# A change to a kernel

A Trainium2 kernel in raw Bass. Each change is traced through the code before it is run; then its result is given, and at the end why.

## The inputs

From the reference program:

~~~python
D_MODEL = 2048
BATCH = 1
SEQ = 256
DEPTH = 1
POOL_WINDOWS = (2, 4, 8, 16)
POOL_GROUPS = 4
POOL_WIDTH = D_MODEL // 2
POOL_GROUP_DIM = POOL_WIDTH // POOL_GROUPS
GLA_HEADS = 4
GLA_KEY_DIM = D_MODEL // 2
GLA_VALUE_DIM = D_MODEL
GLA_HEAD_K = GLA_KEY_DIM // GLA_HEADS
GLA_HEAD_V = GLA_VALUE_DIM // GLA_HEADS
GLA_GATE_RANK = 16
GLA_GATE_TAU = 16.0
GLA_CHUNK = 64
D_FF = -(-8 * D_MODEL // (3 * 256)) * 256
N_BRANCHES = 2
EPS = 1e-6
IN_SIZES = (POOL_WIDTH, GLA_KEY_DIM, GLA_KEY_DIM, GLA_VALUE_DIM, GLA_GATE_RANK, GLA_VALUE_DIM, N_BRANCHES * D_MODEL)
D_IN = sum(IN_SIZES)
DEPTH_2 = 2
MEM_TOKENS = 256
ROPE_THETA = 10000.0
Q_BLOCK = 128
MLA_HEADS = D_MODEL // 256
QK_NOPE_DIM = 128
QK_ROPE_DIM = 64
QK_HEAD_DIM = QK_NOPE_DIM + QK_ROPE_DIM
V_HEAD_DIM = 128
Q_LORA_RANK = D_MODEL // 4
KV_LORA_RANK = D_MODEL // 8
MLA_WIDTH = MLA_HEADS * V_HEAD_DIM
CONV_WIDTH = D_MODEL // 4
CONV_K = 3
MEM_HEADS = 4
MEM_HEAD_DIM = D_MODEL // 16
def setup_inputs(seed=0):
    out = dict(first_inputs(seed))
    for name, value in second_inputs(seed + 1).items():
        if name != "x":
            out[name + "_2"] = value
    return out
def setup_inputs(seed=0):
    import zlib
    import numpy as np
    out = dict(_drawn_inputs(seed))
    spreads = {}
    factors = {'b_branch_gates': 8.0,
     'q_norm_g_2': 8.0,
     'kv_norm_g_2': 8.0,
     'mem_norm_g_2': 8.0,
     'post_norm_g_2': 3.627}
    for name, (base, spread) in spreads.items():
        noise = np.random.default_rng([zlib.crc32(name.encode()), seed]).standard_normal(out[name].shape)
        drawn = base * np.exp(spread * noise) if base else spread * noise
        out[name] = __import__('jax').numpy.asarray(drawn.astype(out[name].dtype))
    for name, factor in factors.items():
        out[name] = (out[name] * factor).astype(out[name].dtype)
    return out
~~~

## The kernel

This version passes the check below. Parts that the changes do not touch are left out, as marked.

~~~python
from contextlib import ExitStack
import numpy as np
import concourse.bass as bass
from concourse import mybir
F32 = mybir.dt.float32
F32R = mybir.dt.float32r
I32 = mybir.dt.int32
ACT = mybir.ActivationFunctionType
ALU = mybir.AluOpType
AX = mybir.AxisListType
T = 256
DM = 2048
# ... lines 13 to 67 left out
def weight_groups(a):
# ... lines 69 to 109 left out
    for l in range(2):
# ... lines 111 to 115 left out
        def ukv(j):
            add(f"ukv{l}{j}", "kvT", w_kv, 512 * j, kts=range(2), ev=("d", 1))
# ... lines 118 to 126 left out
        ukv(0)
        gt(1)
        uq(2)
        ukv(1)
        gt(2)
        uq(3)
        ukv(2)
        add(f"gc{l}", "xT3", w_i, 1344, ev=("a", 2))
        ukv(3)
        add(f"xi{l}", "xT3", w_i, 1856)
        add(f"gb{l}_", "xT3", w_i, 832)
        for c in range(4):
            add(f"o{l}{c}", "yT", w_o, 512 * c, kts=KO, ev=("a" if (l, c) == (0, 3) else "d", 2))
# ... lines 140 to 144 left out
        self.first, self.end, self.evac, self.slabs, self.slab_at = {}, {}, {}, [], []
# ... lines 146 to 192 left out
ROUNDS = ((56, 60, 63, 69), (70, 74, 77, 81), (96, 100, 103, 107), (118, 122, 125, 129), (140, 144, 147, 151),
# ... lines 194 to 196 left out
SEMAPHORES = """mm hi lo ev_a ev_d nh sq st_r st_v rstd scl sq0 warm xsq xrd xss msq mrd mss hT_h hT_l pool_m wp_h wp_l dT_h dT paT_h paT_l gu g_h la_m la_d la_a zq zo d_zq d_zo
qk_c sc_m g_c sd sc_e e_m lev_m dg v_h at_d a_h av_m on_d oT_h oT_l sig mix_d mx_r mix_t mix_h mix_l mem_h mem_l rp rp_a xr xt_t
xt_h xt_l mk_t mk_c f_t f_h f_l fs_d sc mx ex rl pt_t pt_c pv ys yt_t y_h y_l ql_t ql_h ql_l kv_t kv_h kv_l kp_t kp_c qm_t
# ... lines 200 to 204 left out
    def wait_ge(self, sem, value):
        if self.seen.get(id(sem), 0) < value:
            self.seen[id(sem)] = value
            self.engine.wait_ge(sem, value)
class Memory:
    pass
def buffers(nc, ctx):
    m = Memory()
    base = 1152
    def at(name, shape, off, dt=F32):
        return nc.alloc_sbuf_tensor_at(name, shape, dt, offset=base + int(off * 1024))
# ... lines 216 to 219 left out
    m.pb = {i: ctx.enter_context(nc.psum_tensor(f"pb{i}", [128, 512], F32)) for i in (4, 5, 6, 7)}
# ... lines 221 to 277 left out
    m.facc = at("facc", [128, 2, DM], RC + 16)
    m.FST = [at(f"fst{i}", [128, 2, 512], RC + 32 + 4 * i) for i in range(2)]
    m.fT = [halves("fT0", 12, RA, RA + 12), halves("fT1", 12, RC + 40, RC + 52)]
    m.BC2 = at("BC2", [128, DM], RA + 24)
    m.xT3 = halves("xT3", 16, RB, RB + 16)
    m.turned = at("turned", [128, 4, T], 4.5)
    m.squares = [at("sqq", [128, 4, 4, 2, 32], 8), at("sqo", [128, 4, 4, 2, 32], 214.5)]
    m.across = at("across", [128, 4, 4, 2, 32], 218.5)
    m.yT = halves("yT", 16, RA, RA + 16)
    m.qlT = halves("qlT", 4, RA + 8, RA + 24)
    m.kvT = halves("kvT", 2, RA + 6, RA + 22)
    m.qT = [halves(f"qT{i}", 2, RC + 16 + 4 * i, RC + 18 + 4 * i) for i in range(2)]
    m.qTr = [halves(f"qTr{i}", 1, RC + 24 + 2 * i, RC + 25 + 2 * i) for i in range(2)]
    m.kT = [halves(f"kT{i}", 2, RC + 28 + 4 * i, RC + 30 + 4 * i) for i in range(2)]
    m.qmT = halves("qmT", 4, RC + 28, RC + 32)
    m.mkS = halves("mkS", 4, RC + 36, RC + 40)
# ... lines 294 to 301 stand in the diff
    m.rtmp = [at(f"rt{i}", [128, 2, 2, 32], 220 + 0.5 * i) for i in range(4)]
    m.cosT = at("cosT", [128, 2, 32], 222)
    m.sinT = at("sinT", [128, 2, 32], 222.25)
    m.invf = at("invf", [128, 32], 222.5)
    m.posi = at("posi", [128, 2], 222.625, I32)
    m.WO2 = at("WO2", [128, 2, DM], RC + 16)
    m.BC3 = at("BC3", [128, DM], RC + 36)
    m.uT = [at(f"uT{l}", [128, 4, T], 200 + 8 * l) for l in range(2)]
    m.cT = [at(f"cT{l}", [128, 4, T], 204 + 8 * l) for l in range(2)]
    m.acts = {"hT": m.hT, "paT": m.paT, "mixT": m.mixT, "memT": m.memT, "x2T": m.x2T, "fT0": m.fT[0], "fT1": m.fT[1],
              "xT3": m.xT3, "qlT": m.qlT, "kvT": m.kvT, "yT": m.yT}
    used = [0]
    def stat(n):
        used[0] += n
        return m.st[:, used[0] - n:used[0]]
    m.neg_half, m.pf, m.ones, m.first = stat(2), stat(2), stat(1), stat(1)
# ... lines 318 to 320 left out
    m.three = stat(2)
# ... lines 322 to 343 left out
def part(c):
    return slice(c * 512, (c + 1) * 512)
def piece(k):
    return next(i for i, (_, end) in enumerate(PIECES) if k < end)
def ready(p, act, k, layer):
    if act in ("hT", "x2T", "xT3"):
        n = {"hT": 0, "x2T": 0, "xT3": 16 * (layer + 1)}[act]
        return ("hT_l" if act == "hT" else "xt_l"), n + k + 1
    if act in ("paT", "oT"):
        return act + "_l", k + 1
    if act == "mixT":
        return "mix_l", k // 2 + 1
    if act in ("memT", "memA", "memB"):
        return "mem_l", k // 4 + 1 if act == "memT" else {"memA": 4, "memB": 20}[act] + k + 1
    if act in ("qlT", "kvT"):
        return act[:2] + "_l", (4 if act == "qlT" else 2) * layer + k + 1
# ... lines 360 to 366 stand in the diff
    x_in = a["x"].rearrange("b (h p) d -> p (b h) d", p=128)
    def load(j):
        g, kts, _ = p.slabs[j]
        r = m.raw[j % NRAW][:, 0:len(kts) * g.n].rearrange("p (k n) -> p k n", n=g.n)
        o = 0
        for ap, n in g.cols:
            if j >= NRAW:
                w.wait_ge(s["lo"], p.split[j - NRAW])
            e.dma_start(r[:, :, o:o + n], ap[kts[0] * 128:(kts[-1] + 1) * 128, :].rearrange("(k p) n -> p k n", p=128)
                        ).then_inc(s[f"raw{j % NRAW}"], 16)
            o += n
    def load_x(i):
        k = slice(*PIECES[i])
        e.dma_start(m.xT[:, k, :], a["xT"][:, k, :]).then_inc(s[f"d_t{i}"], 16)
    def spread(dst, src):
        e.dma_start(dst[:, :], src.broadcast_to([128, DM])).then_inc(s["d_bc"], 16)
    def memory_again(n):
        for c in range(4):
# ... lines 385 to 391 stand in the diff
                w.wait_ge(s["f_l"], 22)
            e.dma_start(m.memS[n][c % 2][:, :, :], a["memT"][:, 4 * c:4 * c + 4, :]).then_inc(s[f"d_m{c}"], 16)
    def across(src, sem, at0, waits):
        for a in range(4):
            for r in range(4):
                if r % 2 == 0:
                    yield at0 + 2 * a + r // 2
                for sm, value in waits:
                    w.wait_ge(s[sm], value)
                e.dma_start(m.across[32 * r:32 * r + 32, a, :, :, :], src[32 * a:32 * a + 32, r, :, :, :]
                            ).then_inc(s[sem], 16)
    def background():
        yield 9
        e.dma_start(m.poolM[:, :, :, :].rearrange("p a g t -> p (a g t)"), cpool).then_inc(s["d_pm"], 16)
        yield 13
        e.dma_start(m.wpool[:, :, :], a["w_pool"][0].rearrange("g (c p) d -> p (g c) d", p=128)).then_inc(s["d_wp"], 16)
# ... lines 408 to 433 left out
        w.wait_ge(s["mm"], p.end["ya3"])
# ... lines 435 to 441 left out
        for c in range(4):
            yield 483 + 3 * c
            w.wait_ge(s["mm"], p.end["yb3"])
# ... lines 445 to 450 left out
        w.wait_ge(s["mm"], p.end["mv0"])
        spread(m.BC2, a["norm_ffn_post"])
        yield from memory_again(0)
        for l in range(2):
            yield p.first[f"ql{l}"] + ROUNDS[5][2] + 2
# ... lines 456 to 521 left out
def tensor_program(nc, s, m, p):
# ... lines 523 to 525 left out
    bank = {}
    def free(b):
        if b in bank:
            w.wait_ge(s[bank[b][0]], bank[b][1])
    def turn(b, j, src):
        w.wait_ge(s["d_id"], 16)
        for half in range(2):
            o = j * T + half * 128
            ins = e.transpose(pb[b][:, o:o + 128], src[half], ident[:, :])
        return ins
    def turn_pair(b, src, f0):
        for j in range(2):
            ins = turn(b, j, [src[:, half, (f0 + j) * 128:(f0 + j + 1) * 128] for half in range(2)])
        return ins
    def row_sums(at0, src, sem, value, done, stat):
        yield at0
# ... lines 542 to 544 left out
        for half in range(2):
            ins = e.matmul(pb[5][:, half:half + 1], src[:, half * 128:half * 128 + 128], m.ones, start=True, stop=True)
        ins.then_inc(s[done], 1)
        bank[5] = ("st_v", RS[stat])
    def pool(c):
        for i in range(2):
# ... lines 551 to 555 left out
            for f in range(2):
# ... lines 557 to 559 left out
                ins = e.matmul(pb[4 + i][:, o + 128:o + T], late, win[:, 1, 128:T], start=False, stop=True,
                               skip_group_check=True)
            ins.then_inc(s["pool_m"], 1)
        for i in range(2):
# ... lines 564 to 567 left out
            for f in range(2):
                o, cols = pb[4 + i][:, f * T:(f + 1) * T], slice(f * 128, (f + 1) * 128)
                for h in range(2):
# ... lines 571 to 573 left out
                    ins = e.matmul(o, wh[:, cols], dl, start=False, stop=(h == 1))
            ins.then_inc(s["pool_m"], 1)
            bank[4 + i] = ("paT_l", 2 * j + 2)
    def decay():
        for i in range(4):
# ... lines 579 to 586 left out
            bank[b] = ("la_d", 3 * i + 1)
    def head(h):
        V, E = m.HV[h], m.E
        at0 = p.end[f"v{h}"]
        yield at0 + 2
# ... lines 592 to 594 left out
        for half in range(2):
            for ft in range(2):
                c0, o = h * 256 + ft * 128, half * 256 + ft * 128
                ins = e.matmul(pb[4][:, o:o + 128], m.la[:, half, c0:c0 + 128], m.cM[:, half * 128:half * 128 + 128],
                               start=True, stop=True)
        ins.then_inc(s["sc_m"], 1)
        bank[4] = ("g_c", 2 * h + 1)
        for i in range(2):
            yield at0 + 22 + i
            free(4 + i)
            w.wait_ge(s["e_m"], 16 * h + 16)
            for j in range(4):
                for ft in range(2):
                    ins = e.matmul(pb[4 + i][:, j * 128:j * 128 + 128], E[:, 4 * i + j, 0, ft, :], E[:, 4 * i + j, 1, ft, :],
                                   start=(ft == 0), stop=(ft == 1))
            ins.then_inc(s["lev_m"], 1)
            bank[4 + i] = ("at_d", 9 * h + 1 + 2 * i)
        yield at0 + 31
        w.wait_ge(s["at_d"], 9 * h + 9)
        w.wait_ge(s["ev_d"], p.evac[f"v{h}"])
        for half, of in ((0, ((0, 0),)), (1, ((2, 0), (1, 1)))):
            for i, (block, rows) in enumerate(of):
                for n, (x, y) in enumerate(((0, 0), (0, 1), (1, 0))):
                    ins = e.matmul(pb[4 + half][:, :], m.ATS[x][:, block, :], V[y][:, rows, :], start=(i == 0 and n == 0),
                                   stop=(block < 2 and n == 2))
            ins.then_inc(s["av_m"], 1)
        bank[4], bank[5] = ("on_d", 2 * h + 1), ("on_d", 2 * h + 2)
    def mix_turns():
        c = 3
        for i in range(2):
# ... lines 625 to 628 left out
            bank[6 + i] = ("mix_l", 2 * c + i + 1)
    def mk_turns(l):
        for i in range(2):
# ... lines 632 to 635 left out
            bank[6 + i] = ("mk_c", 2 * l + i + 1)
    def residual_turns(r, ats):
        for i in range(8):
# ... lines 639 to 643 left out
            bank[b] = ("xt_l", 16 * r + 2 * i + 2)
    def lat_turns(l, name, n, at0):
        S = m.S2[S2_OF[name]]
        for i in range(n):
            yield at0 + i
# ... lines 649 to 653 left out
            bank[6 + i] = (f"{name}_l", (l * n + i + 1) * 2)
    def attention(l, r, which):
        idx = 2 * (6 * l + r)
        if which == 0:
# ... lines 658 to 660 left out
            if r < 2:
# ... lines 662 to 664 left out
                for ln in range(2):
                    h = 2 * r + ln
                    for qh in range(2):
# ... lines 668 to 670 left out
                        ins = e.matmul(o, m.qmT[1][:, h, qs], m.mkS[0][:, h, :], start=False, stop=True)
                    ins.then_inc(s["sc"], 1)
            else:
# ... lines 674 to 676 left out
                w.wait_ge(s["ev_d"], p.evac[f"ukv{l}{r - 2}"])
                (qh_, ql_), (kh_, kl_) = m.qT[j], m.kT[j]
                for ln in range(2):
                    for qh in range(2):
# ... lines 681 to 685 left out
                        ins = e.matmul(o, m.qTr[j][ln][:, 0, qs], m.kpeT[1][:, 0, :], start=False, stop=True)
                    ins.then_inc(s["sc"], 1)
        if which == 1:
            for ln in range(2):
                free(6 + ln)
                w.wait_ge(s["ex"], 2 * (idx + ln) + 2)
                for kk in range(2):
                    ins = turn(6 + ln, kk, [m.P[ln][:, qh, kk * 128:kk * 128 + 128] for qh in range(2)])
                ins.then_inc(s["pt_t"], 1)
                bank[6 + ln] = ("pt_c", idx + ln + 1)
        if which == 2:
            for ln in range(2):
                h = 2 * r + ln if r < 2 else 2 * (r - 2) + ln
                w.wait_ge(s["pt_c"], idx + ln + 1)
                for qh in range(2):
                    for kk in range(2):
                        v = m.mv[l][:, kk, h * 128:h * 128 + 128] if r < 2 else m.vt[:, kk, h, :]
                        ins = e.matmul(pb[4 + ln][:, qh * 128:qh * 128 + 128], m.PT[ln][:, kk, qh * 128:qh * 128 + 128], v,
# ... lines 704 to 715 stand in the diff
        w.wait_ge(s["ev_a"], p.evac[f"uq{l}{j}"])
        for f in range(2):
            ins = turn(6, f, [S[:, half, f * 192:f * 192 + 128] for half in range(2)])
        ins.then_inc(s["uq_t"], 1)
        bank[6] = ("uq_l", 4 * l + j + 1)
    def uqr_turn(l, j):
        free(7)
        w.wait_ge(s["rp"], RP[f"uq{l}{j}"])
        turn(7, 0, [m.rope_o[:, half, :] for half in range(2)]).then_inc(s["uqr_t"], 1)
        bank[7] = ("uqr_l", 2 * (4 * l + j + 1))
    def layer(l):
        L = p.first[f"ql{l}"]
        yield from lat_turns(l, "ql", 2, L + 19)
        yield from lat_turns(l, "kv", 1, L + 39)
        yield L + 41
# ... lines 731 to 733 left out
        bank[7] = ("kp_l", l + 1)
        for i in range(2):
# ... lines 736 to 739 left out
            bank[6 + i] = ("qm_l", 2 * l + i + 1)
        for r in range(2):
            for which in range(4):
                yield L + ROUNDS[r][which]
                attention(l, r, which)
                if r == 1 and which == 0:
                    yield L + UQ_N[0]
                    uq_turn(l, 0)
                if r == 1 and which == 2:
# ... lines 749 to 754 left out
        for r in range(2, 6):
            for which in range(4):
                yield L + ROUNDS[r][which]
                attention(l, r, which)
# ... lines 759 to 764 left out
        for i in range(2):
# ... lines 766 to 769 left out
            bank[6 + i] = ("u_c", 2 * l + i + 1)
        for i in range(2):
# ... lines 772 to 775 left out
            bank[6 + i] = ("gbm", 2 * l + i + 1)
    def background():
# ... lines 778 to 787 left out
        for l in range(2):
# ... lines 789 to 791 left out
            yield from layer(l)
# ... lines 793 to 798 left out
    for i, g in enumerate(p.groups):
        acc = m.pm[i % 2]
        layer_of = int(g.name[2:3]) if g.act in ("xT3", "qlT", "kvT") and g.name[:2] != "uk" else 0
        if g.act in ("xT3", "qlT", "kvT", "yT"):
            layer_of = 1 if p.first[g.name] >= p.first["ql1"] else 0
        for k in g.kts:
# ... lines 805 to 816 left out
            elif g.act in ("fT0", "fT1"):
# ... lines 818 to 826 left out
            at0 = (n - p.slabs[j][2]) * g.n
            c = slice(at0, at0 + g.n)
            first, last = k == g.kts[0], k == g.kts[-1]
            if g.swap:
                o = acc[0:96, 0, 0:T]
                hs, ls = (x[:, 6 * at0:6 * at0 + 96] for x in (h, l))
                e.matmul(o, hs, ah[:, kk, :], start=first, stop=False)
                e.matmul(o, ls, ah[:, kk, :], start=False, stop=False)
                ins = e.matmul(o, hs, al[:, kk, :], start=False, stop=last)
            elif n == 0:
                for x, y, sem in ((ah, h, "hi"), (al, h, "hT_l"), (ah, l, "lo")):
                    w.wait_ge(s[sem], 1)
                    for half in range(2):
                        ins = e.matmul(acc[:, half, :], x[:, 0, half * 128:half * 128 + 128], y[:, c], start=(sem == "hi"),
                                       stop=False)
            elif g.name.startswith("ukv"):
                for b in range(2):
                    o, c = acc[:, 0, b * T:(b + 1) * T], slice(at0 + b * 128, at0 + b * 128 + 128)
# ... lines 845 to 847 left out
                c = slice(at0 + 256, at0 + 512)
                for half in range(2):
# ... lines 850 to 852 left out
                    ins = e.matmul(o, al[:, kk, t], h[:, c], start=False, stop=last, skip_group_check=True)
            else:
                for half in range(1 if g.name == LAST else 2):
# ... lines 856 to 859 left out
                    ins = e.matmul(o, al[:, kk, t], h[:, c], start=False, stop=last)
            if g.name != LAST:
                ins.then_inc(s["mm"], 1)
            elif last:
                ins.then_inc(s["half"], 1)
# ... lines 865 to 869 left out
    for i, k in enumerate(g.kts):
# ... lines 871 to 875 left out
        e.matmul(acc[:, 1, :], al[:, k, 128:T], h[:, c], start=False, stop=(k == g.kts[-1])).then_inc(s["mm"], 1)
def scalar_program(nc, s, m, xT, lead, p):
# ... lines 878 to 885 left out
    e.activation(m.first, m.ones, ACT.Copy).then_inc(s["sq0"], 1)
# ... lines 887 to 894 left out
    def view(b, n=2):
        return m.pb[b][:, 0:n * T].rearrange("p (n t) -> p n t", t=T)
    def heads_copied(h):
# ... lines 898 to 900 left out
        e.activation(m.HQ[h][:, :, :, :].rearrange("p h f (a t) -> p f h a t", a=4),
                     m.across[:, :, 0:2, :, :].rearrange("p a f h t -> p f h a t"), ACT.Copy).then_inc(s["qk_c"], 1)
        for half in range(2):
            e.activation(m.HK[h][:, 1 - half, :, :].rearrange("p f (a t) -> p f a t", a=4),
                         m.across[:, :, 2:4, half, :].rearrange("p a f t -> p f a t"), ACT.Copy).then_inc(s["qk_c"], 1)
    def high_across(h):
        for k in range(4):
            w.wait_ge(s["d_zo"], 256 * h + 256)
            e.activation(m.oT[h][0][:, k, :].rearrange("p (h a t) -> p h a t", h=2, a=4),
                         m.across[:, :, k, :, :].rearrange("p a h t -> p h a t"), ACT.Copy, scale=m.gcol("gla", k)
                         ).then_inc(s["oT_h"], 1)
    def high_gain(b, dst, k0, gname, g0, sem):
        w.wait_ge(s["d_gain"], 16)
        for j in range(2):
            e.activation(dst[:, k0 + j, :], view(b)[:, j, :], ACT.Copy, scale=m.gcol(gname, g0 + j)).then_inc(s[sem], 1)
    def taken(i, name, dst, func=ACT.Copy, scale=None, n=512):
        acc = m.pm[p.groups.index(p.g[name]) % 2]
        w.wait_ge(s["mm"], p.end[name])
        for half in range(2):
            e.activation(dst[:, half, 0:n], acc[:, half, 0:n], func, scale=m.rs[scale][:, half:half + 1]
                         ).then_inc(s["ev_a"], 1)
    def out_squares(name, key, c):
        acc = m.pm[p.groups.index(p.g[name]) % 2]
        w.wait_ge(s["mm"], p.end[name])
        for half in range(2):
            squares(acc[:, half, :], m.ssq[key][:, half * 4 + c:half * 4 + c + 1])
    def out_last(name, dst):
        acc = m.pm[p.groups.index(p.g[name]) % 2]
        for half in range(2):
            e.activation(dst[:, half, part(3)], acc[:, half, :], ACT.Copy).then_inc(s["ev_a"], 1)
    def attention(l, r, which):
        idx = 2 * (6 * l + r)
        if which == 0:
            for ln in range(2):
                nb, ls = m.lane[ln][1], m.lane[ln][2]
# ... lines 936 to 952 stand in the diff
                  "uq3": ("uq_t", 4 * l + 3)}[key]
        roped = {"uq0": f"kv{l}", "uq1": f"kv{l}", "uq2": f"uq{l}1", "uq3": f"uq{l}2"}[key]
        w.wait_ge(s["rstd"], RS[f"ql{l}"])
        w.wait_ge(s[before[0]], before[1])
        w.wait_ge(s["rp"], RP[roped])
        taken(0, f"uq{l}{j}", m.S2[S2_OF[key]], scale=f"ql{l}", n=384)
    def uq_copy(l, j):
        w.wait_ge(s["uq_t"], 4 * l + j + 1)
        if j >= 2:
            w.wait_ge(s["sc"], 12 * l + 2 * j + 2)
        e.activation(m.qT[j % 2][0][:, :, :], view(6), ACT.Copy).then_inc(s["uq_c"], 1)
    def uqr_copy(l, j):
        w.wait_ge(s["uqr_t"], 4 * l + j + 1)
        if j >= 2:
            w.wait_ge(s["sc"], 12 * l + 2 * j + 2)
        for ln in range(2):
            rows = slice(64 * ln, 64 * ln + 64)
            e.activation(m.qTr[j % 2][ln][rows, 0, :], m.pb[7][rows, 0:T], ACT.Copy).then_inc(s["uqr_c"], 1)
    def ukv_taken(l, j):
        name = f"ukv{l}{j}"
        acc = m.pm[p.groups.index(p.g[name]) % 2]
        w.wait_ge(s["mm"], p.end[name])
# ... lines 975 to 978 left out
        e.activation(m.vt[:, :, 2 * j:2 * j + 2, :], acc[:, 1, :].rearrange("p (a h d) -> p a h d", a=2, h=2), ACT.Copy
                     ).then_inc(s["uk_c"], 1)
        e.activation(m.kT[j % 2][0][:, :, :], acc[:, 0, :].rearrange("p (n t) -> p n t", n=2), ACT.Copy
                     ).then_inc(s["uk_c"], 1)
    def gate_taken(l, g):
        w.wait_ge(s["rstd"], RS[f"r{l + 1}"])
        if l:
            w.wait_ge(s["ys"], 24)
# ... lines 987 to 989 left out
    def memory_high(n, c):
        yield p.first[MEM_FROM[n]] + MEM_SPLITS[n][c]
        if n:
            w.wait_ge(s["ys"], 24)
            w.wait_ge(s["gb_t"], 2)
        else:
            w.wait_ge(s["mm"], p.end["d23"])
        w.wait_ge(s[f"d_m{c}"], 32 + 16 * n)
        for k in range(4):
            e.activation((m.memA, m.memB)[n][c // 2][0][:, c % 2 * 4 + k, :], m.memS[n][c % 2][:, k, :], ACT.Copy,
                         scale=m.gcol("mem1", 4 * c + k)).then_inc(s["mem_h"], 1)
    def residual_high(r, i, b, gname, over):
        w.wait_ge(s["xt_t"], 8 * r + i + 1)
        w.wait_ge(s["mm"], p.end[over])
# ... lines 1004 to 1008 left out
    def layer(l):
        L = p.first[f"ql{l}"]
# ... lines 1011 to 1019 left out
        if l:
            for i in range(2):
# ... lines 1022 to 1024 left out
                e.activation(m.mkT[1][:, 2 * i:2 * i + 2, :], view(6 + i), ACT.Copy).then_inc(s["mk_c"], 1)
# ... lines 1026 to 1046 left out
        for half in range(2):
            e.activation(m.S2[1][:, half, 0:256], m.S2[1][:, half, 0:256], ACT.Copy, scale=m.rs[f"kv{l}"][:, half:half + 1]
# ... lines 1049 to 1053 left out
        e.activation(m.mkS[0][:, :, :], m.mkT[l][:, :, :], ACT.Copy).then_inc(s["mk_h"], 1)
        yield L + 42
        w.wait_ge(s["kp_t"], l + 1)
        if l:
            w.wait_ge(s["pv"], 12)
        e.activation(m.kpeT[0][:, :, :], view(7, 1), ACT.Copy).then_inc(s["kp_c"], 1)
        yield p.end[f"qm{l}"]
        w.wait_ge(s["ql_t"], 2 * l + 2)
        w.wait_ge(s["sq"], SQ[f"ql{l}"])
        taken(0, f"qm{l}", m.S2[0], scale=f"r{r}")
        for i in range(2):
            yield L + 51 + 2 * i
            w.wait_ge(s["qm_t"], 2 * l + i + 1)
            e.activation(m.qmT[0][:, 2 * i:2 * i + 2, :], view(6 + i), ACT.Copy).then_inc(s["qm_c"], 1)
        yield L + ROUNDS[0][0] + 2
        attention(l, 0, 0)
        yield p.end[f"gt{l}3"]
# ... lines 1071 to 1084 stand in the diff
        yield p.end[f"uq{l}1"]
        uq_taken(l, 1)
        yield p.end[f"ukv{l}0"]
        ukv_taken(l, 0)
        yield L + UQ_N[1] + 1
        uq_copy(l, 1)
        yield L + UQ_R[1] + 1
        uqr_copy(l, 1)
        for rr in range(2, 6):
            yield L + ROUNDS[rr][0] + 2
            attention(l, rr, 0)
            if rr < 4:
                yield p.end[f"gt{l}{rr - 1}"]
                gate_taken(l, rr - 1)
            if rr == 4:
                yield p.end[f"gc{l}"]
# ... lines 1101 to 1107 stand in the diff
                uq_taken(l, rr)
            if rr < 5:
                yield p.end[f"ukv{l}{rr - 1}"]
                ukv_taken(l, rr - 1)
            if rr < 4:
                yield L + UQ_N[rr] + 1
                uq_copy(l, rr)
            if rr < 4:
                yield L + UQ_R[rr] + 1
                uqr_copy(l, rr)
        for i in range(2):
            yield L + 172 + 2 * i
            w.wait_ge(s["u_t"], 2 * l + i + 1)
            w.wait_ge(s["pv"], 12 * l + 4)
            e.activation(m.uT[l][:, 2 * i:2 * i + 2, :], view(6 + i), ACT.Copy).then_inc(s["u_c"], 1)
        for i in range(2):
            yield L + 187 + i
            w.wait_ge(s["mm"], p.end[f"uq{l}3"])
            w.wait_ge(s["gbm"], 2 * l + i + 1)
            e.activation(m.yT[0][:, 8 + 2 * i:10 + 2 * i, :], m.cT[l][:, 2 * i:2 * i + 2, :], ACT.Copy
# ... lines 1128 to 1138 left out
        else:
# ... lines 1140 to 1142 left out
            w.wait_ge(s["mm"], p.end[LAST])
            squares(acc[:, 1, :], m.ssq["lay1"][:, 7:8])
    def background():
        for k in range(16):
            yield k - 1 if k < 2 else k // 2
            w.wait_ge(s[f"d_t{piece(k)}"], 16)
            e.activation(m.hT[0][:, k, :], m.xT[:, k, :], ACT.Copy, scale=m.lead[:, k:k + 1]).then_inc(s["hT_h"], 1)
# ... lines 1150 to 1152 left out
        def pooled(c):
            for i in range(2):
# ... lines 1155 to 1157 left out
                e.activation(m.dT[0][:, ft0:ft0 + 2, :], view(4 + i), ACT.Copy).then_inc(s["dT_h"], 1)
# ... lines 1159 to 1162 left out
        for i in range(2):
# ... lines 1164 to 1166 left out
            e.activation(m.wpS[0][:, 4 * i:4 * i + 4, :], m.wpool[:, 4 * i:4 * i + 4, :], ACT.Copy).then_inc(s["wp_h"], 1)
# ... lines 1168 to 1175 left out
        e.activation(m.wguS[:, :], m.wgu[:, :], ACT.Copy).then_inc(s["gu"], 1)
        yield p.end["g"]
        w.wait_ge(s["mm"], p.end["g"])
        e.activation(m.glrT[:, :], m.pm[0][0:96, 0, 0:T], ACT.Copy).then_inc(s["g_h"], 1)
# ... lines 1180 to 1184 left out
        for h in range(4):
# ... lines 1186 to 1197 left out
            w.wait_ge(s["mm"], p.end[f"v{h}"])
            for half in range(2):
                e.activation(m.HV[h][0][:, half, :], acc[:, half, :], ACT.Copy, scale=m.rs["x"][:, half:half + 1]
# ... lines 1201 to 1206 left out
            e.activation(m.G[:, 0:2, :, :], G, ACT.Copy).then_inc(s["g_c"], 1)
            w.wait_ge(s["g_c"], 2 * h + 1)
            e.activation(m.G[:, 2, :, :], m.G[:, 0, :, :], ACT.Copy).then_inc(s["g_c"], 1)
# ... lines 1210 to 1228 left out
            e.activation(m.ATS[0][:, :, :], m.AT[:, :, :], ACT.Copy).then_inc(s["a_h"], 1)
# ... lines 1230 to 1233 left out
        for c in range(4):
# ... lines 1235 to 1242 left out
            for i in range(2):
# ... lines 1244 to 1249 left out
                e.activation(m.mixT[0][:, 4 * c + 2 * i:4 * c + 2 * i + 2, :],
                             view(6 + i) if c == 3 else m.turned[:, 2 * i:2 * i + 2, :], ACT.Copy).then_inc(s["mix_h"], 1)
# ... lines 1252 to 1258 left out
        for c in range(4):
            yield 500 + 2 * c
            w.wait_ge(s["mm"], p.end["gb3"])
            w.wait_ge(s[f"d_m{c}"], 16)
            e.activation(m.memT[0][:, 4 * c:4 * c + 4, :], m.memR[c][:, :, :], ACT.Copy).then_inc(s["mem_h"], 1)
# ... lines 1264 to 1276 left out
        for i in range(2):
            yield p.end["mk0"] + 3 + 2 * i
            w.wait_ge(s["mk_t"], i + 1)
            e.activation(m.mkT[0][:, 2 * i:2 * i + 2, :], view(6 + i), ACT.Copy).then_inc(s["mk_c"], 1)
# ... lines 1281 to 1285 left out
        for q, (c0, n) in enumerate(PARTS):
            for c in range(c0, c0 + n):
# ... lines 1288 to 1292 left out
                for i in range(2):
                    yield p.end[f"fu{c}"] + 10 + i
                    k = 4 * (c - c0) + 2 * i
                    w.wait_ge(s["mm"], p.end["mv0"] if q < 2 else p.end[f"d{q - 2}3"])
                    w.wait_ge(s["sq"], SQ["r0"])
                    w.wait_ge(s["f_t"], c + 1)
                    e.activation(m.fT[q % 2][0][:, k:k + 2, :], m.turned[:, 2 * i:2 * i + 2, :], ACT.Copy
                                 ).then_inc(s["f_h"], 1)
            if q == 1:
                for c in range(4):
                    yield p.end[f"d0{c}"]
                    acc = m.pm[p.groups.index(p.g[f"d0{c}"]) % 2]
                    w.wait_ge(s["mm"], p.end[f"d0{c}"])
                    w.wait_ge(s["xr"], 8)
                    e.activation(m.facc[:, :, part(c)], acc[:, :, :], ACT.Copy).then_inc(s["ev_a"], 1)
# ... lines 1308 to 1313 left out
        for l in range(2):
            yield from layer(l)
# ... lines 1316 to 1318 left out
    for j, (g, kts, _) in enumerate(p.slabs):
# ... lines 1320 to 1325 left out
        if p.slot[j] >= NSPLIT:
            w.wait_ge(s["mm"], p.end["gb1_"])
        elif j >= NSPLIT:
            w.wait_ge(s["mm"], p.slab_end(j - NSPLIT))
        if g.swap:
            e.activation(six(h, len(kts)), once(r, len(kts)), ACT.Copy).then_inc(s["hi"], 1)
        elif g.gain is None:
            n = len(kts) * g.n
            e.activation(h[:, 0:n], r[:, 0:n], ACT.Copy).then_inc(s["hi"], 1)
        else:
            for i, k in enumerate(kts):
                c = slice(i * g.n, (i + 1) * g.n)
                e.activation(h[:, c], r[:, c], ACT.Copy, scale=m.gcol(g.gain, k)).then_inc(s["hi"], 1)
    while due <= p.steps:
        due = next(bg, p.steps + 1)
def vector_program(nc, s, m, p):
# ... lines 1342 to 1344 left out
    def view(b, n=2):
        return m.pb[b][:, 0:n * T].rearrange("p (n t) -> p n t", t=T)
    def turn(src, at0, sem, written, value):
        yield at0
        w.wait_ge(s[written], value)
        for row in range(4):
            of = src[32 * row:32 * row + 32, :, :].rearrange("p h (k r c) -> p h k r c", r=4, c=32)
            for r in range(4):
                if r % 2 == 0:
                    yield at0 + 2 * row + r // 2
                to = m.turned[32 * r:32 * r + 32, :, :].rearrange("p k (h a t) -> p h k a t", h=2, a=4)
                ins = e.transpose(to[:, :, :, row, :], of[:, :, :, r, :])
        ins.then_inc(s[sem], 1)
# ... lines 1358 to 1360 left out
    def low_across(h):
        w.wait_ge(s["d_gain"], 16)
        for k in range(4):
            w.wait_ge(s["oT_h"], 4 * h + k + 1)
            for half in range(2):
                hi, lo = (x[:, k, half * 128:half * 128 + 128].rearrange("p (a t) -> p a t", a=4) for x in m.oT[h])
                ins = e.scalar_tensor_tensor(lo, m.across[:, :, k, half, :], m.gcol("gla", k), hi.bitcast(F32), ALU.mult,
                                             ALU.subtract)
            ins.then_inc(s["oT_l"], 1)
    def low_turned(i, dst, k0, after, value, sem):
        w.wait_ge(s[after], value)
        e.tensor_tensor(dst[1][:, k0:k0 + 2, :], m.turned[:, 2 * i:2 * i + 2, :], dst[0][:, k0:k0 + 2, :].bitcast(F32),
                        ALU.subtract).then_inc(s[sem], 1)
    def low(b, dst, k0, n, after, value, sem):
        w.wait_ge(s[after], value)
        e.tensor_tensor(dst[1][:, k0:k0 + n, :], view(b, n), dst[0][:, k0:k0 + n, :].bitcast(F32), ALU.subtract
                        ).then_inc(s[sem], 1)
    def low_gain(b, dst, k0, gname, g0, after, value, sem):
        w.wait_ge(s["d_gain"], 16)
        w.wait_ge(s[after], value)
        for j in range(2):
            e.scalar_tensor_tensor(dst[1][:, k0 + j, :], view(b)[:, j, :], m.gcol(gname, g0 + j),
                                   dst[0][:, k0 + j, :].bitcast(F32), ALU.mult, ALU.subtract).then_inc(s[sem], 1)
    def variance(name, width, squares, four=True):
        src = m.ssq[name]
        w.wait_ge(s["sq"], squares)
        if four:
# ... lines 1388 to 1423 left out
    def last_halves():
# ... lines 1425 to 1429 left out
        e.tensor_scalar(m.three, m.sum["lay1"], 1.0 / DM, EPS, ALU.mult, ALU.add).then_inc(s["st_r"], 1)
        red[0] += 1
        for half in range(2):
            w.wait_ge(s["sq"], SQ[LAST] - 1 + half)
            w.wait_ge(s["st_r"], red[0])
            e.scalar_tensor_tensor(m.var["lay1"][:, half:half + 1], m.ssq["lay1"][:, 4 * half + 3:4 * half + 4], 1.0 / DM,
                                   m.three[:, half:half + 1], ALU.mult, ALU.add).then_inc(s["st_v"], 1)
# ... lines 1437 to 1462 left out
    def memory_low(n, c):
# ... lines 1464 to 1470 left out
        for k in range(4):
            w.wait_ge(s["mem_h"], 16 * n + 4 + 4 * c + k + 1)
            e.scalar_tensor_tensor(piece[1][:, c % 2 * 4 + k, :], m.memS[n][c % 2][:, k, :], m.gcol("mem1", 4 * c + k),
                                   piece[0][:, c % 2 * 4 + k, :].bitcast(F32), ALU.mult, ALU.subtract
                                   ).then_inc(s["mem_l"], 1)
    def rope(src, dst, heads, first):
# ... lines 1477 to 1489 left out
        e.tensor_tensor(d1, v[0], v[1], ALU.subtract).then_inc(s["rp"], 1)
        w.wait_ge(s["rp"], first + 4)
        e.tensor_tensor(d2, v[2], v[3], ALU.add).then_inc(s["rp"], 1)
    def rope_tables():
# ... lines 1494 to 1509 left out
        step(e.tensor_tensor, ql, q, qh, ALU.subtract)
# ... lines 1511 to 1525 left out
    def attention(l, r, which):
        idx = 2 * (6 * l + r)
        scale = 128.0 ** -0.5 if r < 2 else 192.0 ** -0.5
        for ln in range(2):
            n = idx + ln
            mx, nb, ls, rl = m.lane[ln]
            if which == 0:
# ... lines 1533 to 1535 left out
                w.wait_ge(s["mx"], 2 * n + 1)
                e.tensor_scalar(nb, mx, -scale, None, ALU.mult).then_inc(s["mx"], 1)
            if which == 1:
                w.wait_ge(s["ex"], 2 * n + 2)
                e.reciprocal(rl, ls).then_inc(s["rl"], 1)
            if which == 2:
                w.wait_ge(s["pt_t"], n + 1)
                e.tensor_copy(m.PT[ln][:, :, :], m.pb[6 + ln][:, :].rearrange("p (k t) -> p k t", k=2)
                              ).then_inc(s["pt_c"], 1)
            if which == 3:
                h = 2 * r + ln if r < 2 else 2 * (r - 2) + ln
                g = 3 if r < 2 else h // 4
                w.wait_ge(s["pv"], n + 1)
                w.wait_ge(s["rl"], n + 1)
                w.wait_ge(s["ev_a"], p.evac[f"gt{l}{g}"])
                for qh in range(2):
# ... lines 1552 to 1560 stand in the diff
        for ln in range(2):
            rows, other = slice(64 * ln, 64 * ln + 64), slice(64 - 64 * ln, 128 - 64 * ln)
            q = m.qTr[j % 2][ln]
            w.wait_ge(s["uqr_c"], 2 * (4 * l + j) + ln + 1)
            e.tensor_tensor(q[other, 0, :], m.pb[7][rows, 0:T], q[rows, 0, :].bitcast(F32), ALU.subtract
                            ).then_inc(s["uqr_l"], 1)
    def uq_rope(l, j):
        S = m.S2[S2_OF[f"uq{j}"]][:, :, 0:384].rearrange("p a (h d) -> p a h d", h=2)
        O = m.rope_o[:, :, :].rearrange("p a (h d) -> p a h d", h=2)
        w.wait_ge(s["ev_a"], p.evac[f"uq{l}{j}"])
        if l or j:
            w.wait_ge(s["uqr_t"], 4 * l + j)
        rope((S[:, :, :, 128:160], S[:, :, :, 160:192]), (O[:, :, :, 0:32], O[:, :, :, 32:64]), 2, RP[f"uq{l}{j}"] - 6)
    def layer(l):
        L = p.first[f"ql{l}"]
        yield p.end[f"ql{l}"]
# ... lines 1577 to 1593 left out
        e.tensor_tensor(m.mkS[1][:, :, :], m.mkT[l][:, :, :], m.mkS[0][:, :, :].bitcast(F32), ALU.subtract
                        ).then_inc(s["mk_l"], 1)
        yield L + 42
        low(7, m.kpeT, 0, 1, "kp_c", l + 1, "kp_l")
        for i in range(2):
            yield L + 51 + 2 * i
            low(6 + i, m.qmT, 2 * i, 2, "qm_c", 2 * l + i + 1, "qm_l")
        for r in range(6):
            one, two, three, four = (L + x for x in ROUNDS[r])
            yield one + 1
            attention(l, r, 0)
            if r == 1:
                yield L + UQ_N[0] + 1
                uq_low(l, 0)
            yield one + 4
            attention(l, r, 1)
            yield two + 1
# ... lines 1611 to 1616 stand in the diff
            if r == 0:
                yield p.end[f"uq{l}0"]
                uq_rope(l, 0)
            if r == 5:
                yield p.end[f"xi{l}"]
                acc = banks(f"xi{l}")
                w.wait_ge(s["mm"], p.end[f"xi{l}"])
                w.wait_ge(s["ev_a"], p.evac[f"gc{l}"])
# ... lines 1625 to 1631 stand in the diff
                uq_rope(l, r)
                yield L + UQ_N[r] + 1
                uq_low(l, r)
            if 1 <= r <= 4:
                yield p.end[f"ukv{l}{r - 1}"] + 1
                w.wait_ge(s["uk_c"], 2 * (4 * l + r))
                k, acc = m.kT[(r - 1) % 2], banks(f"ukv{l}{r - 1}")
                e.tensor_tensor(k[1][:, :, :], acc[:, 0, :].rearrange("p (n t) -> p n t", n=2), k[0][:, :, :].bitcast(F32),
                                ALU.subtract).then_inc(s["ev_d"], 1)
            if 1 <= r <= 3:
                yield L + UQ_R[r] + 1
                uqr_low(l, r)
        for ft in range(4):
            if ft % 2 == 0:
                yield L + 175 + ft
            n = 20 * l + 5 * ft
# ... lines 1648 to 1662 left out
        w.wait_ge(s["mm"], p.end[f"gb{l}_"])
# ... lines 1664 to 1667 left out
        for i in range(2):
# ... lines 1669 to 1672 left out
            e.tensor_tensor(cv, view(6 + i), cv, ALU.mult).then_inc(s["gbm"], 1)
            w.wait_ge(s["c_h"], 2 * l + i + 1)
            e.tensor_tensor(m.yT[1][:, 8 + 2 * i:10 + 2 * i, :], cv, m.yT[0][:, 8 + 2 * i:10 + 2 * i, :].bitcast(F32),
                            ALU.subtract).then_inc(s["c_l"], 1)
# ... lines 1677 to 1701 left out
    def head(h):
        at0 = p.end[f"v{h}"]
        E, AT, G = m.E, m.AT, m.G
        yield at0
# ... lines 1706 to 1709 left out
        for half in range(2):
            w.wait_ge(s["v_h"], 2 * h + half + 1)
            e.scalar_tensor_tensor(m.HV[h][1][:, half, :], acc[:, half, :], m.rs["x"][:, half:half + 1],
                                   m.HV[h][0][:, half, :].bitcast(F32), ALU.mult, ALU.subtract).then_inc(s["ev_d"], 1)
        for n, (l, mm) in enumerate(WORKED):
            yield at0 + 4 + n
# ... lines 1716 to 1718 left out
            if l == 7:
                end, middle = (G[:, b, :, c:c + 1].broadcast_to([128, 2, 64]) for b, c in ((0, 0), (1, 63)))
                e.tensor_tensor(E[:, 7, 0, :, 0:64], end, G[:, 0, :, 0:64], ALU.subtract).then_inc(s["sd"], 1)
# ... lines 1722 to 1726 left out
            if l != 6:
                to = strided(G, 256 + mm - 1, (257, 2), (2 * mm, 128 // mm), (0, mm))
                e.tensor_tensor(key_columns(E, l, mm), to, woven(G, 256, mm), ALU.subtract).then_inc(s["sd"], 1)
            if l == 0:
                e.tensor_copy(query_columns(E, l, mm), woven(G, 0, mm)).then_inc(s["sd"], 1)
            else:
                since = strided(G, mm, (255, 2), (2 * mm, 128 // mm), (0, mm))
                e.tensor_tensor(query_columns(E, l, mm), woven(G, 0, mm), since, ALU.subtract).then_inc(s["sd"], 1)
        for n, (l, mm) in enumerate(WORKED):
            if n % 2 == 0:
                yield at0 + 13 + n
# ... lines 1738 to 1742 left out
            else:
                keys, queries = woven(m.HK[h], 0, mm), woven(m.HQ[h], 0, mm)
                ke, qe = key_columns(E, l, mm), query_columns(E, l, mm)
# ... lines 1746 to 1751 left out
        for i in range(2):
            yield at0 + 23 + i
# ... lines 1754 to 1767 left out
        yield at0 + 25
# ... lines 1769 to 1775 left out
        yield at0 + 28
# ... lines 1777 to 1779 left out
        e.tensor_tensor(m.ATS[1][:, :, :], AT[:, :, :], m.ATS[0][:, :, :].bitcast(F32), ALU.subtract).then_inc(s["at_d"], 1)
        if h:
            yield at0 + 30
            low_across(h - 1)
        R = m.ring[2 + h % 2]
        for half in range(2):
            yield at0 + 32 + half
# ... lines 1787 to 1795 left out
        yield at0 + (36 if h < 3 else 33)
# ... lines 1797 to 1800 left out
    def pooled(c):
        for i in range(2):
            ft0, j = 4 * c + 2 * i, 2 * c + i
            yield POOL[c] + 1 + i
            low(4 + i, m.dT, ft0, 2, "dT_h", j + 1, "dT")
# ... lines 1806 to 1809 left out
    def decay():
# ... lines 1811 to 1824 left out
        for i in range(4):
# ... lines 1826 to 1828 left out
            e.tensor_tensor(lo, lo, m.latmp[:, i, :], ALU.subtract).then_inc(s["la_d"], 1)
    def background():
        w.wait_ge(s["d_t0"], 16)
        for k in range(16):
            yield k - 1 if k < 2 else k // 2
            w.wait_ge(s["hT_h"], k + 1)
            e.scalar_tensor_tensor(m.hT[1][:, k, :], m.xT[:, k, :], m.lead[:, k:k + 1], m.hT[0][:, k, :].bitcast(F32),
                                   ALU.mult, ALU.subtract).then_inc(s["hT_l"], 1)
# ... lines 1837 to 1839 left out
        for i in range(2):
            yield POOL[0] - 3 + i
            w.wait_ge(s["wp_h"], i + 1)
            e.tensor_tensor(m.wpS[1][:, 4 * i:4 * i + 4, :], m.wpool[:, 4 * i:4 * i + 4, :],
                            m.wpS[0][:, 4 * i:4 * i + 4, :].bitcast(F32), ALU.subtract).then_inc(s["wp_l"], 1)
# ... lines 1845 to 1847 left out
        e.tensor_tensor(m.wguS[32:64, :], m.wgu[32:64, :], m.wguS[32:64, :].bitcast(F32), ALU.subtract).then_inc(s["gu"], 1)
        yield p.end["g"] + 1
        w.wait_ge(s["g_h"], 1)
        e.tensor_tensor(m.glrT[64:96, :], m.pm[0][64:96, 0, 0:T], m.glrT[64:96, :].bitcast(F32), ALU.subtract
# ... lines 1852 to 1857 left out
        for c in range(4):
            for br in range(2):
# ... lines 1860 to 1862 left out
                w.wait_ge(s["mm"], p.end[name])
# ... lines 1864 to 1871 left out
            for br in range(2):
# ... lines 1873 to 1875 left out
                w.wait_ge(s["mm"], p.end[name])
# ... lines 1877 to 1882 left out
            if c == 3:
                yield from rope_tables()
                for i in range(2):
                    yield p.end[f"yb{c}"] + 6 + i
                    low(6 + i, m.mixT, 4 * c + 2 * i, 2, "mix_h", 2 * c + i + 1, "mix_l")
# ... lines 1888 to 1892 left out
        for c in range(3):
            yield p.end[f"wo{c}"]
            scaled_out(f"wo{c}", m.WO, c, m.BC, 16, SQ[f"wo{c}"])
            if c == 1:
                for i in range(4):
                    yield 501 + 2 * i
                    w.wait_ge(s["mem_h"], i + 1)
                    e.tensor_tensor(m.memT[1][:, 4 * i:4 * i + 4, :], m.memR[i][:, :, :],
                                    m.memT[0][:, 4 * i:4 * i + 4, :].bitcast(F32), ALU.subtract).then_inc(s["mem_l"], 1)
# ... lines 1902 to 1920 left out
        for q, (c0, n) in enumerate(PARTS):
            for c in range(c0, c0 + n):
                yield p.end[f"fu{c}"]
                acc, S = banks(f"fu{c}"), m.FST[c % 2]
                w.wait_ge(s["mm"], p.end[f"fu{c}"])
# ... lines 1926 to 1933 left out
            for d in ((1,) if q == 2 else (2, 3) if q == 3 else ()):
                for c in range(4):
# ... lines 1936 to 1940 left out
                    w.wait_ge(s["mm"], p.end[name])
# ... lines 1942 to 1957 left out
        yield from layer(0)
        yield from residual(1, "lay0", m.WO2, ("ev_d", p.evac["o02"]))
        yield from layer(1)
# ... lines 1961 to 1964 left out
    for j, (g, kts, _) in enumerate(p.slabs):
# ... lines 1966 to 1971 left out
        if g.swap:
            e.tensor_tensor(six(l, len(kts)), once(r, len(kts)), six(h, len(kts)).bitcast(F32), ALU.subtract
                            ).then_inc(s["lo"], 1)
        elif g.gain is None:
            n = len(kts) * g.n
            e.tensor_tensor(l[:, 0:n], r[:, 0:n], h[:, 0:n].bitcast(F32), ALU.subtract).then_inc(s["lo"], 1)
        else:
            w.wait_ge(s["d_gain"], 16)
            for i, k in enumerate(kts):
                c = slice(i * g.n, (i + 1) * g.n)
                e.scalar_tensor_tensor(l[:, c], r[:, c], m.gcol(g.gain, k), h[:, c].bitcast(F32), ALU.mult, ALU.subtract
# ... lines 1983 to 2040 left out
~~~

## The check

Each version is built for the chip and then run in the instruction-level simulator with its race detector on. The run must end, and the outputs must be finite and agree with the reference within bounds. A version can fail by a data race, a semaphore race, a deadlock, NaN or inf, wrong values, a read of memory that it has not written, or a refusal by the build. The simulator fills memory that was never written with NaN and refuses most reads of bytes that still belong to an earlier tile. The race detector takes semaphore waits and drains, with what follows from them, as order. Queue order serves between TensorE's matmuls and transposes, except in the row-tile case below; on another engine it does not order a compute instruction's write after an earlier compute instruction's read, whatever the distance. It also counts as data races, when nothing orders them, two engines on one PSUM bank and 32-partition quadrant, reads included; two matmuls from different row tiles of one tiling mode into one bank and quadrant; and two Pool instructions in which different Q7 cores both read or both write the same 16 partitions, the cores being counted from each operand's start partition. A wait on an engine's compute instruction covers its earlier compute instructions. Most reads of SBUF or PSUM bytes last written under another tensor's name are refused, padding included.

## Change 1, to the kernel above

~~~diff
--- before.py
+++ after.py
@@ -294,8 +294,10 @@
     m.vt = at("vt", [128, 2, 8, 128], RC + 36)
     m.gates = [at(f"gt{i}", [128, 2, 512], RC + 44 + 4 * i) for i in range(4)]
     m.S2 = [at(f"s2{i}", [128, 2, 512], RC + 60 + 4 * i) for i in range(2)]
-    m.P = [at("P0", [128, 2, T], 4.5), at("P1", [128, 2, T], 6.5)]
+    m.PP = at("PP", [128, 2, 2, T], 4.5)
+    m.P = [m.PP[:, ln, :, :] for ln in range(2)]
     m.PT = [at("PT0", [128, 2, T], 8.5), at("PT1", [128, 2, T], 216)]
+    m.yR = at("yR", [128, 2, T], 2.5)
     m.kpeT = halves("kpeT", 1, 10.5, 218)
     m.kpd = at("kpd", [128, 2, 128], 218)
     m.rope_o = at("rope_o", [128, 2, 128], 219)
@@ -360,7 +362,7 @@
     if k in (8, 9, 10, 11):
         return "c_l", 2 * layer + (k - 8) // 2 + 1
     r, ln = ((k - 12) // 2, k % 2) if k >= 12 else (2 + k // 2, k % 2)
-    return "y_l", 12 * layer + 2 * r + ln + 1
+    return "y_l", 7 * layer + r + 1 + (r == 5 and ln)
 def sync_program(nc, s, m, a, cst, cpool, gains, out, p):
     e = nc.sync
     w = Waits(e)
@@ -385,7 +387,7 @@
             yield p.first[MEM_FROM[n]] + MEM_LOADS[n][c]
             if n:
                 w.wait_ge(s["mm"], p.end["mv1"])
-                w.wait_ge(s["yt_t"], 12)
+                w.wait_ge(s["yt_t"], 7)
             if c >= 2:
                 w.wait_ge(s["mem_l"], 16 * n + 4 + 4 * (c - 1))
             elif n == 0 and c == 1:
@@ -704,12 +706,12 @@
                                        start=(kk == 0), stop=(kk == 1))
                 ins.then_inc(s["pv"], 1)
                 bank[4 + ln] = ("ys", 2 * (idx + ln) + 2)
-        if which == 3:
+        if which == 3 and r == 5:
             for ln in range(2):
                 free(6 + ln)
                 w.wait_ge(s["ys"], 2 * (idx + ln) + 2)
                 turn(6 + ln, 0, [m.P[ln][:, qh, 0:128] for qh in range(2)]).then_inc(s["yt_t"], 1)
-                bank[6 + ln] = ("y_l", idx + ln + 1)
+                bank[6 + ln] = ("y_l", 7 * l + r + ln + 1)
     def uq_turn(l, j):
         S = m.S2[S2_OF[f"uq{j}"]]
         free(6)
@@ -936,17 +938,19 @@
                 scale = 128.0 ** -0.5 if r < 2 else 192.0 ** -0.5
                 w.wait_ge(s["mx"], 2 * (idx + ln) + 2)
                 if idx:
-                    w.wait_ge(s["yt_t"], idx + ln - 1)
+                    w.wait_ge(s["yt_t"], 7 * l + r if r else 7 * l - 1 + ln)
                 for qh in range(2):
                     e.activation(m.P[ln][:, qh, :], m.pb[4 + ln][:, qh * T:qh * T + T], ACT.Exp, bias=nb[:, qh:qh + 1],
                                  scale=scale, accum_out=ls[:, qh:qh + 1]).then_inc(s["ex"], 1)
-        if which == 1:
+        if which == 1 and r < 5:
+            k = 12 + 2 * r if r < 2 else 2 * (r - 2)
+            w.wait_ge(s["yt_t"], 7 * l + r + 1)
+            e.activation(m.yT[0][:, k:k + 2, :], m.yR[:, :, :], ACT.Copy).then_inc(s["y_h"], 1)
+        elif which == 1:
             for ln in range(2):
-                k = 12 + 2 * r + ln if r < 2 else 2 * (r - 2) + ln
-                if k in (6, 7):
-                    w.wait_ge(s["mm"], p.end[f"ukv{l}3"])
-                w.wait_ge(s["yt_t"], idx + ln + 1)
-                e.activation(m.yT[0][:, k:k + 1, :], view(6 + ln, 1), ACT.Copy).then_inc(s["y_h"], 1)
+                w.wait_ge(s["mm"], p.end[f"ukv{l}3"])
+                w.wait_ge(s["yt_t"], 7 * l + r + ln + 1)
+                e.activation(m.yT[0][:, 6 + ln:7 + ln, :], view(6 + ln, 1), ACT.Copy).then_inc(s["y_h"], 1)
     def uq_taken(l, j):
         key = f"uq{j}"
         before = {"uq0": ("kv_t", l + 1), "uq1": ("qm_t", 2 * l + 2), "uq2": ("uq_t", 4 * l + 2),
@@ -1071,14 +1075,14 @@
         gate_taken(l, 3)
         yield p.end[f"uq{l}0"]
         uq_taken(l, 0)
-        yield L + ROUNDS[0][3] + 1
+        yield L + ROUNDS[0][2] + 7
         attention(l, 0, 1)
         yield L + ROUNDS[1][0] + 2
         attention(l, 1, 0)
         uq_copy(l, 0)
         yield L + UQ_R[0] + 1
         uqr_copy(l, 0)
-        yield L + ROUNDS[1][3] + 1
+        yield L + ROUNDS[1][2] + 7
         attention(l, 1, 1)
         yield p.end[f"gt{l}0"]
         gate_taken(l, 0)
@@ -1101,7 +1105,7 @@
                 w.wait_ge(s["uq_t"], 4 * l + 4)
                 w.wait_ge(s["rp"], RP[f"uq{l}3"])
                 taken(0, f"gc{l}", m.S2[0], scale=f"r{r}")
-            yield L + ROUNDS[rr][3] + 1
+            yield L + ROUNDS[rr][2] + 7 if rr < 5 else L + ROUNDS[rr][3] + 1
             attention(l, rr, 1)
             if rr < 4:
                 yield p.end[f"uq{l}{rr}"]
@@ -1552,9 +1556,22 @@
                     e.scalar_tensor_tensor(m.P[ln][:, qh, 0:128], m.pb[4 + ln][:, qh * 128:qh * 128 + 128], rl[:, qh:qh + 1],
                                            m.gates[g][:, qh, (h % 4) * 128:(h % 4) * 128 + 128], ALU.mult, ALU.mult
                                            ).then_inc(s["ys"], 1)
-            if which == 4:
-                k = 12 + 2 * r + ln if r < 2 else 2 * (r - 2) + ln
-                low(6 + ln, m.yT, k, 1, "y_h", n + 1, "y_l")
+            if which == 4 and r == 5:
+                low(6 + ln, m.yT, 6 + ln, 1, "y_h", 7 * l + r + ln + 1, "y_l")
+        if which == 4 and r < 5:
+            k = 12 + 2 * r if r < 2 else 2 * (r - 2)
+            w.wait_ge(s["y_h"], 7 * l + r + 1)
+            e.tensor_tensor(m.yT[1][:, k:k + 2, :], m.yR[:, :, :], m.yT[0][:, k:k + 2, :].bitcast(F32), ALU.subtract
+                            ).then_inc(s["y_l"], 1)
+    def results_turned(l, r, at0):
+        yield at0
+        w.wait_ge(s["ys"], 2 * (2 * (6 * l + r) + 2))
+        for a in range(4):
+            yield at0 + a
+            for c in range(4):
+                ins = e.transpose(m.yR[32 * c:32 * c + 32, :, :].rearrange("p n (h a t) -> p n h a t", h=2, a=4)[:, :, :, a, :],
+                                  m.PP[32 * a:32 * a + 32, :, :, 32 * c:32 * c + 32])
+        ins.then_inc(s["yt_t"], 1)
     def uq_low(l, j):
         low(6, m.qT[j % 2], 0, 2, "uq_c", 4 * l + j + 1, "uq_l")
     def uqr_low(l, j):
@@ -1611,6 +1628,8 @@
             attention(l, r, 2)
             yield three + 2
             attention(l, r, 3)
+            if r < 5:
+                yield from results_turned(l, r, three + 2)
             if r == 1:
                 yield L + UQ_R[0] + 1
                 uqr_low(l, 0)
@@ -1625,7 +1644,7 @@
                 for half in range(2):
                     e.scalar_tensor_tensor(m.S2[0][:, half, :], acc[:, half, :], m.rs[f"r{l + 1}"][:, half:half + 1],
                                            m.S2[0][:, half, :], ALU.mult, ALU.mult).then_inc(s["ev_d"], 1)
-            yield four + 1
+            yield three + 8 if r < 5 else four + 1
             attention(l, r, 4)
             if 1 <= r <= 3:
                 yield p.end[f"uq{l}{r}"]
~~~

### Trace

1. The hunks, in order.
- Buffers: `P0`, `P1` become views of one tensor `PP` [128,2,2,256] at 4.5; new `yR` [128,2,256] fp32 at 2.5 (2 KiB, 2.5 to 4.5).
- `ready`: `y_l` target becomes `7*layer + r + 1 + (r == 5 and ln)`.
- `memory_again`: `yt_t` wait 12 becomes 7.
- TensorE `attention`, `which == 3`: only for r = 5; banks 6, 7 then released on `y_l`. Rounds 0 to 4 lose the block with its `free(6+ln)` and `ys` waits.
- ScalarE `attention`: new `yt_t` value before Exp; r < 5 copies `yR` into `yT[0][:, k:k+2]`; r = 5 keeps the PSUM copy.
- ScalarE `layer`: three yield points move to `ROUNDS[..][2] + 7`.
- VectorE: r < 5 low half computed from `yR`; new `results_turned`, 16 block transposes `PP` to `yR`, one `yt_t` increment.
- VectorE `layer`: calls `results_turned`; yield moves to `three + 8`.

2. Counts. Per layer `yt_t` gets 5 increments from VectorE (r = 0..4) and 2 from TensorE (r = 5): 7. `y_h` and `y_l` likewise get 5 + 2. `ready` for l = 0: k = 12, 13 gives r = 0, value 1; k = 0, 1 gives r = 2, value 3; k = 6 gives 6; k = 7 gives 7. For l = 1, k = 7 gives 14. The sync wait of 7 is the end of layer 0, as 12 was. All agree.

3. Two engines now increment `yt_t`; can a wait be met by the wrong one? TensorE's increment 6 follows `wait ys >= 2*(10+0)+2 = 22`, which VectorE raises in round 5, after its increment 5 in round 4; a wait on an engine's compute instruction covers its earlier compute instructions. VectorE's increment 8 follows `wait ys >= 28`, behind `pv`, `ex` of layer 1 round 0, whose Exp for ln = 1 waits `yt_t >= 7`. The increments form one chain.

4. Exp overwrites `P[ln]` after the transposes read it. For r ≥ 1 the wait is `7*l + r`, the increment on the last transpose of round r−1: l = 0, r = 1 gives 1; r = 5 gives 5; l = 1, r = 5 gives 12. For l = 1, r = 0: 6 and 7, TensorE's turns of round 5. Covered in every trip.

5. Layout. Input `PP[32a.., n, h, 32c..]`, output `yR[32c.., n, h*128 + 32a ..]`; both are [32,2,2,32]. Token h*128+32a+p, feature 32c+j of lane n lands at partition 32c+j, column h*128+32a+p. That is what `turn` produced. The Trainium skill, "VectorE: DVE Perf Modes", states the engine transposes 32×32 blocks SBUF to SBUF; each operand takes 32 partitions from a multiple of 32 through dim 0, and there is one input. `k:k+2` holds ln = 0, 1. Values are right when ordered. The read of `PP` follows `wait ys >= 4*(6l+r)+4`, the last `ys` of the round.

6. Reuse of `yR`. Readers in round r: the ScalarE copy (`y_h`) and VectorE's `tensor_tensor(m.yT[1]..., m.yR, ...)` (`y_l`). Writer in round r+1: the transposes, whose only wait is `ys`. Is there a chain?
- ScalarE read: VectorE waits `y_h >= 7l+r+1` in round r before round r+1 is issued. Closed.
- VectorE read, l = 0, r = 0 (`y_l` = 1): queue order does not count for a write after a read. The wait `ys >= 8` is met by VectorE's own round-1 `scalar_tensor_tensor` instructions, issued after the `y_l` instruction. The check states that a wait on an engine's compute instruction covers its earlier compute instructions, so `ys >= 8` covers it. The `Waits` cache does not drop it, since VectorE shows no earlier wait on `ys` at that value. Same for r = 3 to 4 (`ys >= 20`) and layer 1 round 0 (`ys >= 28`). Closed by that line.

7. First write of `yR`, bytes 2.5 to 4.5 KiB. The earlier owner is in left-out lines 216 to 277. The write happens deep in layer 0; each round rewrites all 512 columns on all 128 partitions before a read. A live neighbour under another name cannot be seen here.

8. Removed `free(6+ln)` and `ys` waits on TensorE, r < 5.
- Banks 6, 7: `bank[6+ln]` stays `("pt_c", idx+ln+1)`, the last reader, and `which == 2` waits on that `pt_c` itself. The next writers (`uq_turn`, `uqr_turn`, `which == 1`) call `free`. Closed.
- Banks 4, 5: VectorE reads them until `ys`. `bank[4+ln] = ("ys", ...)` remains; the score matmuls' waits are in left-out lines 658 to 685.
- `m.vt` and `m.gates`: `ukv_taken` writes fresh slices 2j; `gate_taken` waits `ys >= 24` for l = 1.

9. First writes into `yT` and its aliases. `yT` hi at RA + k KiB, `kvT` hi at RA+6..8 (k = 6, 7), `qlT` hi at RA+8..12 (k = 8..11). Rounds 0 to 4 write k = 12..15 and 0..5, free of both. k = 6, 7 keep `mm >= end[ukv3]`. Formerly the write followed TensorE's turn; now the chain is `pv`, `ys`, `yt_t`, still behind TensorE's `pv` matmul of the round. Only groups issued between `three` and `four` are lost from it: steps 63 to 69 in round 0, which read `xT3` or `qlT`. In layer 1 the old `yT` readers, the `o0c` groups, come before `ql1`, hence before `pv`. `BC2` at RA+24 overlaps lo k = 8..15; its VectorE readers precede the `ys` wait. `memA`, `memB` offsets are left out; the groups reading them are not visible.

10. Deadlock. Round 0: VectorE `ys` at L+65, transposes L+65..68, ScalarE copy at L+70, VectorE low at L+71; round 1 scores at L+70, VectorE max at L+71 after the low, Exp at L+72 waits `yt_t >= 1`. Each producer is placed before its consumer. Round 1: three = 77, transposes 79..82, then `uqr_low(l,0)` needs `uqr_c`, issued on ScalarE before the copy at 84; low at 85. `uqr_copy` depends on TensorE and `rp` from round 0, not on later VectorE work. Rounds 2 to 4: copy at 110, low at 111, then in rounds 2 and 3 `uq_taken`, `uq_rope` at group ends, in the same relative order. Here a late yield only delays issue. Round 5 is as before. No cycle.

11. Name change `PP`: it overlaps `turned` (4.5 to 8.5) as `P0`, `P1` did; Exp writes all 256 columns of both halves before the turns read. `turned` users lie in the FFN, before the layers.

12. Weighing. No printed line gives a fault. The riskiest new access is the transposes overwriting `yR` after VectorE's own read, closed by `w.wait_ge(s["ys"], 2 * (2 * (6 * l + r) + 2))`. Residual risks are the unseen owner of bytes 2.5 to 4.5 and an ordering lost with TensorE's `ys` wait; either would show as a race or a stale-name read. The forecast is a pass.

Verdict before the run: it passes the check (chance of passing: 66 in 100).

### Result

The version passed the check. It also gave the right result on a Trainium2 chip.

## Why change 1 passed

A near version read memory that it had not written, or went out of bounds:

~~~text
RuntimeError: Attempt to read data for sbuf tensor PP_214 (id: 171) accessed memory that's potentially conflicting with
  - P0_210 (line 215, 
~~~

From that version to this one:

~~~diff
--- before.py
+++ after.py
@@ -295,7 +295,7 @@
     m.gates = [at(f"gt{i}", [128, 2, 512], RC + 44 + 4 * i) for i in range(4)]
     m.S2 = [at(f"s2{i}", [128, 2, 512], RC + 60 + 4 * i) for i in range(2)]
-    m.P = [at("P0", [128, 2, T], 4.5), at("P1", [128, 2, T], 6.5)]
+    m.PP = at("PP", [128, 2, 2, T], 4.5)
+    m.P = [m.PP[:, ln, :, :] for ln in range(2)]
     m.PT = [at("PT0", [128, 2, T], 8.5), at("PT1", [128, 2, T], 216)]
-    m.PP = at("PP", [128, 2, 2, T], 4.5)
     m.yR = at("yR", [128, 2, T], 2.5)
     m.kpeT = halves("kpeT", 1, 10.5, 218)
~~~

The weak point is the new read in `results_turned`. One VectorE transpose takes `m.PP[32 * a:32 * a + 32, :, :, 32 * c:32 * c + 32]`, spanning both lanes, while Exp and the gating `scalar_tensor_tensor` write through `m.P[ln]`.

The deciding rule comes from the check's description: most reads of SBUF or PSUM bytes last written under another tensor's name are refused. The line `m.P = [m.PP[:, ln, :, :] for ln in range(2)]` makes each `m.P[ln]` a view, so writers and reader share the name `PP`.

The near version kept `P0` at 4.5 and `P1` at 6.5, 2 KiB each, and laid the 4 KiB `PP` over them. Nothing wrote under `PP`, and the message reports a read of `PP_214` conflicting with `P0_210`. It names no instruction. The reader is likely the first transpose of layer 0, round 0, since `results_turned` is the only printed reader of `m.PP` by that name. The addresses match in both versions, so that refusal concerns names; no chip run of that version is shown.

The order comes from waits in the code. `w.wait_ge(s["ys"], 2 * (2 * (6 * l + r) + 2))` (4, 8, up to 20 in layer 0) puts the transposes after the round's last gating write, and Exp's `yt_t` wait holds the next overwrite of `PP`.

The trace in hindsight. Steps 1 and 11 decided it: `P0`, `P1` are views of `PP`, written by Exp before any read, though step 12 ranked `yR` as riskier.

Step 10, "Rounds 2 to 4: copy at 110, low at 111", holds for round 2 alone; round 3 gives 132 and 133, round 4 gives 154 and 155. Step 11, "`turned` users lie in the FFN", omits the copy into `m.mixT[0]`, which also reads `m.turned`. Step 8, "`ukv_taken` writes fresh slices 2j", is not so: `m.vt` starts at RC + 36, as `mkS` does, and layer 1 rewrites the slices that layer 0 read.

Steps 7, 8 (banks 4, 5) and 9 (`memA`, `memB`, the groups at steps 63 to 69) rested on left-out lines. The pass settles those doubts for the check: no stale read around `yR`, and no race from TensorE's dropped `ys` wait.

To carry over. When a change reads several neighbouring buffers through one wider tensor at a fixed offset, check that the writers use views of that same tensor, since this check refuses most reads of bytes last written under another name.
